# A change to a kernel

A Trainium2 kernel in Tile. Each change is traced through the code before it is run; then its result is given, and at the end why.

## The inputs

From the reference program:

~~~python
D_MODEL = 1024
BATCH = 1
SEQ = 256
DEPTH = 2
N_RET_HEADS = 4
RET_QK_DIM = D_MODEL // N_RET_HEADS
RET_V_DIM = 2 * RET_QK_DIM
RET_QK_TOTAL = N_RET_HEADS * RET_QK_DIM
RET_V_TOTAL = N_RET_HEADS * RET_V_DIM
RET_IN_WIDTH = 2 * RET_QK_TOTAL + 2 * RET_V_TOTAL
RET_CHUNK = 128
ROPE_BASE = 10000.0
POOL_WINDOWS = (2, 4, 8, 16)
POOL_GROUPS = len(POOL_WINDOWS)
POOL_GROUP_WIDTH = D_MODEL // POOL_GROUPS
D_FF = ((8 * D_MODEL // 3 + 255) // 256) * 256
N_EXPERTS = 8
TOP_K = 2
D_FF_EXPERT = 7 * D_MODEL // 2
MOE_BLOCK = 256
N_MOD = 6
EPS = 1e-6
N_A = (DEPTH + 1) // 2
N_B = DEPTH // 2
kernel_name = 'hybrid_retention_pool_moe_adaln'
_drawn_inputs = setup_inputs
def setup_inputs(seed: int = 0) -> dict:
    key = jax.random.key(seed)
    ks = jax.random.split(key, 24)
    f32 = jnp.float32
    nrm = lambda k, shape, s: jax.random.normal(k, shape, f32) * s
    D = D_MODEL
    return {
        'x': nrm(ks[0], (BATCH, SEQ, D), 1.0),
        'c': nrm(ks[1], (BATCH, D), 1.0),
        'ada_w': nrm(ks[2], (DEPTH, D, N_MOD * D), 0.5 * D ** -0.5),
        'ada_b': nrm(ks[3], (DEPTH, N_MOD * D), 0.01),
        'norm_gain': 1.0 + nrm(ks[4], (DEPTH, 2, D), 0.05),
        'ret_w_in': nrm(ks[5], (N_A, D, RET_IN_WIDTH), D ** -0.5),
        'ret_gn_gain': 1.0 + nrm(ks[6], (N_A, RET_V_TOTAL), 0.05),
        'ret_w_out': nrm(ks[7], (N_A, RET_V_TOTAL, D), RET_V_TOTAL ** -0.5),
        'ffn_w_gate': nrm(ks[8], (N_A, D, D_FF), D ** -0.5),
        'ffn_w_up': nrm(ks[9], (N_A, D, D_FF), D ** -0.5),
        'ffn_w_down': nrm(ks[10], (N_A, D_FF, D), D_FF ** -0.5),
        'pool_w': nrm(ks[11], (N_B, POOL_GROUPS, POOL_GROUP_WIDTH, POOL_GROUP_WIDTH), POOL_GROUP_WIDTH ** -0.5),
        'pool_b': nrm(ks[12], (N_B, POOL_GROUPS, POOL_GROUP_WIDTH), 0.01),
        'pool_scale': 1.0 + nrm(ks[13], (N_B, D), 0.1),
        'moe_router': nrm(ks[14], (N_B, D, N_EXPERTS), D ** -0.5),
        'moe_w_gate': nrm(ks[15], (N_B, N_EXPERTS, D, D_FF_EXPERT), D ** -0.5),
        'moe_w_up': nrm(ks[16], (N_B, N_EXPERTS, D, D_FF_EXPERT), D ** -0.5),
        'moe_w_down': nrm(ks[17], (N_B, N_EXPERTS, D_FF_EXPERT, D), D_FF_EXPERT ** -0.5),
        'final_norm_gain': 1.0 + nrm(ks[18], (D,), 0.05),
    }
def setup_inputs(seed=0):
    import zlib
    import numpy as np
    out = dict(_drawn_inputs(seed))
    spreads = {}
    factors = {'ada_b': 3.062, 'ret_gn_gain': 5.315, 'pool_b': 23.048, 'pool_scale': 2.676}
    for name, (base, spread) in spreads.items():
        noise = np.random.default_rng([zlib.crc32(name.encode()), seed]).standard_normal(out[name].shape)
        drawn = base * np.exp(spread * noise) if base else spread * noise
        out[name] = __import__('jax').numpy.asarray(drawn.astype(out[name].dtype))
    for name, factor in factors.items():
        out[name] = (out[name] * factor).astype(out[name].dtype)
    return out
~~~

## The kernel

This version passes the check below. Parts that the changes do not touch are left out, as marked.

~~~python
import math
from collections import deque
from contextlib import ExitStack, contextmanager, nullcontext
import concourse.bass as bass
import concourse.tile as tile
from concourse import mybir
from concourse.bass import ds
from concourse._compat import with_exitstack
F = mybir.dt.float32
R = mybir.dt.float32r
I32 = mybir.dt.int32
AF = mybir.ActivationFunctionType
ALU = mybir.AluOpType
AX = mybir.AxisListType
PSUM = bass.MemoryType.PSUM
SP = mybir.EngineType.SP
P = 128
D = 1024
KD = D // P
T = 256
TB = T // P
EPS = 1e-6
NH = 4
DV = 512
DFF = 2816
NFB = DFF // 256
NE = 8
DFE = 3584
NJ = DFE // 512
WINDOWS = (2, 4, 8, 16)
C_GAIN, C_ADAB, C_PB, C_PS, C_FG, C_GN, C_RT = 0, 32, 128, 136, 144, 152, 168
N_COLS = C_RT + 64
K_ID, K_TRI, K_IOTA, K_LOW, K_DM = 0, 128, 256, 384, 448
K_CS = K_DM + NH * 384
K_BAND = K_CS + 2 * TB * P
N_CONST = K_BAND + 4 * 384
W_FIRST = (8, 4, 0, 2)
W_REST = (5, 9, 1, 3, 6, 10, 7, 11)
N_RAW, N_SPL, N_E8 = 6, 3, 4
HALF = P // 2
N_WIDE = 3
PLACES = (None, 3, 0, 4, 1, 5, 2, 6)
WIDE = tuple(r is None or r < N_WIDE for r in PLACES)
ALWAYS = math.inf
SPARE = ((8, "a8", 2, 2), (11, "kd", 1, 3), (12, "qk", 1, 10), (12, "cb", 1, ALWAYS), (9, "T_l", 1, ALWAYS))
ADA_B, ADA_O, ADA_F = (1, 1, 1, 1, 1, 1, 1, 1), (3, 3, 0, 0), (0, 0, 4, 4, 3, 3, 3, 3, 3, 3, 0)
@with_exitstack
def trunk(ctx, tc, x, cols, c_row, const, ada_0, ada, w_0, w_in, w_out, f_gu, f_dn, pool_w, m_g, m_u, m_d, out):
    nc = tc.nc
    cst = ctx.enter_context(tc.tile_pool(name="cst", bufs=1))
    act = ctx.enter_context(tc.tile_pool(name="act", bufs=1))
    sm = ctx.enter_context(tc.tile_pool(name="sm", bufs=3))
    psA = ctx.enter_context(tc.tile_pool(name="psA", bufs=6, space=PSUM))
    psT = ctx.enter_context(tc.tile_pool(name="psT", bufs=2, space=PSUM))
    def bank():
        return psA.tile([P, 512], F, tag="a", name="bank")
    def tbank():
        return psT.tile([P, 512], F, tag="t", name="tbank")
    def buf(tag, shape, bufs=1, dt=F, name=None):
        return act.tile([P] + shape, dt, tag=tag, name=name or tag, bufs=bufs)
    def w2(shape, name, dt=F):
        return buf("w2", shape, 4, dt, name)
    c1 = act.tile([1, D], F, tag="g_row", name="c1", bufs=1)
    nc.sync.dma_start(c1, c_row)
    xs = cst.tile([P, TB, D], F, name="xs")
    for b in range(TB):
        nc.sync.dma_start(xs[:, b], x[b * P:(b + 1) * P, :])
    kp = cst.tile([P, K_DM], F, name="kp")
    ident = kp[:, K_ID:K_ID + P]
    col = cst.tile([P, N_COLS], F, name="col")
    nc.sync.dma_start(ident, const[:, K_ID:K_ID + P])
    ada_first = act.tile([P, 2048], F, tag="raw", name="raw", bufs=N_RAW)
    nc.sync.dma_start(ada_first, ada_0[0])
    nc.sync.dma_start(col, cols)
    one = cst.tile([P, 1], F, name="one")
    nc.vector.memset(one, 1.0)
    ones = one.to_broadcast([P, P])
    fold = cst.tile([P, HALF], F, name="fold")
    nc.vector.tensor_add(fold, ident[:, 0:HALF], ident[:, HALF:P])
    cb = buf("cb", [2048])[:, :D]
    silu_c = nc.scalar.activation(c1, c1, AF.Silu)
    for h in range(2):
        ps = tbank()
        nc.tensor.matmul(ps, one[0:1].to_broadcast([1, P]), c1[:, 512 * h:512 * (h + 1)], start=True, stop=True)
        nc.vector.tensor_copy(cb[:, 512 * h:512 * (h + 1)], ps)
    def split(hi, lo, src, engine=nc.vector):
        return nc.scalar.activation(hi, src, AF.Copy), engine.tensor_sub(lo, src, hi.bitcast(F))
    @contextmanager
    def behind(*instructions):
        with ExitStack() as s:
            for i in instructions:
                s.enter_context(tc.issue_after(i.ins))
            yield
    ring = deque([("raw", N_RAW, ALWAYS)] * N_RAW)
    def load(src, in_halves=False):
        tag, bufs, uses = ring.popleft()
        if uses > 1:
            ring.append((tag, bufs, uses - 1))
        t = buf(tag, [2048], bufs, name="raw")
        n = 1024 if in_halves else 2048
        for c in range(0, 2048, n):
            nc.sync.dma_start(t[:, c:c + n], src[:, c:c + n])
        return t
    def weights(src, step=2048, held=((), (), (), ()), in_halves=False):
        parts, splits = [], []
        for h in range(0, src.shape[1], 2048):
            t = load(src[:, h:h + 2048], in_halves)
            hi = buf("w_hi", [2048], N_SPL, R)
            lo = buf("w_lo", [2048], N_SPL, R)
            for c in range(0, 2048, step):
                strip = slice(c, c + step)
                with behind(*held[len(splits)]):
                    splits.append(split(hi[:, strip], lo[:, strip], t[:, strip]))
            parts.append((hi, lo))
        def at(c, n=512):
            hi, lo = parts[c // 2048]
            return hi[:, c % 2048:c % 2048 + n], lo[:, c % 2048:c % 2048 + n]
        at.splits = splits
        return at
    def mm3(ps, xh, xl, wh, wl, start, stop):
        nc.tensor.matmul(ps, xh, wh, start=start, stop=False)
        nc.tensor.matmul(ps, xh, wl, start=False, stop=False)
        nc.tensor.matmul(ps, xl, wh, start=False, stop=stop)
    mod = cst.tile([P, 96], F, name="mod")
    def ada_sums(src, ms, w=None):
        if w is None:
            w = load(src)
        for s, m in zip((w[:, :D], w[:, D:]), ms):
            nc.vector.scalar_tensor_tensor(s, s, 1.0, cb, op0=ALU.mult, op1=ALU.mult, accum_out=mod[:, m:m + 1])
    ada_done = 0
    def ada_next(n):
        nonlocal ada_done
        for _ in range(n):
            if ada_done < 40:
                m = 16 + 2 * ada_done
                ada_sums(ada[ada_done], (m, m + 1))
                ada_done += 1
                if m % 8 == 6:
                    s = slice(m - 6, m + 2)
                    nc.vector.tensor_add(mod[:, s], mod[:, s], col[:, C_ADAB + m - 6:C_ADAB + m + 2])
    def mcol(l, m):
        return mod[:, 48 * l + 8 * m:48 * l + 8 * m + 8]
    def row_to(ps, cols4):
        for i in range(4):
            nc.tensor.transpose(ps[:, i * P:(i + 1) * P], cols4[:, i:i + 1].to_broadcast([P, P]), ident)
    def row(r, cols8):
        for h in range(0, KD, 4):
            ps = tbank()
            row_to(ps, cols8[:, h:h + 4])
            nc.scalar.activation(r[:, h * P:(h + 4) * P], ps, AF.Copy)
        return r
    def gain_of(l, i):
        c = C_GAIN + (2 * l + i) * KD
        return col[:, c:c + KD]
    def acol(l, s, gain):
        a = cst.tile([P, KD], F, name=f"acol{l}{s}")
        nc.vector.scalar_tensor_tensor(a, mcol(l, s + 1), 1.0, gain, op0=ALU.add, op1=ALU.mult)
        return a
    def rstd_of(ss, scale, n=1):
        v = sm.tile([P, n], F, tag="var", name="var")
        nc.vector.tensor_scalar(v, ss, scale, EPS, op0=ALU.mult, op1=ALU.add)
        s = sm.tile([P, n], F, tag="sd", name="sd")
        root = nc.scalar.activation(s, v, AF.Sqrt)
        r = sm.tile([P, n], F, tag="rstd", name="rstd")
        nc.vector.reciprocal(r, s)
        return r, root
    def norm_scale(b, junk):
        ss = sm.tile([P, 2], F, tag="ss", name="ss")
        for n in range(2):
            c = slice(512 * n, 512 * (n + 1))
            nc.scalar.activation(junk[:, c], xs[:, b, c], AF.Square, accum_out=ss[:, n:n + 1])
        v = sm.tile([P, 1], F, tag="ssum", name="ssum")
        nc.vector.tensor_add(v, ss[:, 0:1], ss[:, 1:2])
        return rstd_of(v, 1.0 / D)
    def table(func, after):
        t = sm.tile([P, 1], F, tag="tab", name="tab")
        nc.scalar.activation(t, after, func, scale=0.0)
    def normed(xn, b):
        rs, root = norm_scale(b, xn[:, b])
        return root, nc.vector.tensor_scalar_mul(xn[:, b], xs[:, b], rs), rs
    def hT_parts():
        return buf("T_h", [KD, T], dt=R), buf("T_l", [KD, T], dt=R)
    def mod_f(vector, out, ps, a, s, k):
        if vector:
            nc.vector.tensor_scalar(out, ps, a[:, k:k + 1], s[:, k:k + 1], op0=ALU.mult, op1=ALU.add)
        else:
            nc.scalar.activation(out, ps, AF.Identity, scale=a[:, k:k + 1], bias=s[:, k:k + 1])
    def mod_T(hi, lo, ps, a, s, k, vector=False):
        t = w2([ps.shape[1]], "hT_f")
        mod_f(vector, t, ps, a, s, k)
        return split(hi, lo, t)
    def transpose4(src):
        ps = tbank()
        for i in range(4):
            nc.tensor.transpose(ps[:, i * P:(i + 1) * P], src[:, i * P:(i + 1) * P], ident)
        return ps
    def tok(b):
        return slice(b * P, (b + 1) * P)
    with behind(silu_c):
        table(AF.Sqrt, one)
    xn = buf("a8", [TB, D], 2, name="xn")
    for b in range(TB):
        normed(xn, b)
    hh, hl = hT_parts()
    a1 = cst.tile([P, KD], F, name="a1")
    xT = buf("e8", [KD, T], N_E8, name="xT")
    for b in range(TB):
        for g in range(0, KD, 4):
            ps = transpose4(xn[:, b, g * P:(g + 4) * P])
            nc.scalar.activation(xT[:, g:g + 4, tok(b)], ps.rearrange("p (c t) -> p c t", c=4), AF.Copy)
    scale1 = cst.tile([P, KD], F, name="scale1")
    nc.vector.tensor_scalar(scale1, col[:, C_ADAB + 8:C_ADAB + 16], 1.0, None, op0=ALU.add)
    first = [[tbank() for _ in range(TB)]] + [[bank() for _ in range(TB)] for _ in range(3)]
    for k in range(KD):
        ada_sums(ada_0[k], (k, 8 + k), None if k else ada_first)
        nc.gpsimd.tensor_add(mod[:, k:k + 1], mod[:, k:k + 1], col[:, C_ADAB + k:C_ADAB + k + 1])
        nc.vector.scalar_tensor_tensor(a1[:, k:k + 1], mod[:, 8 + k:9 + k], scale1[:, k:k + 1], gain_of(0, 0)[:, k:k + 1],
                                       op0=ALU.add, op1=ALU.mult)
        h_k = mod_T(hh[:, k], hl[:, k], xT[:, k], a1, mod, k)
        at = weights(w_0[k], 1024, held=((), h_k))
        for f in range(4):
            wh, wl = at(512 * f)
            for b in range(TB):
                mm3(first[f][b], hh[:, k, tok(b)], hl[:, k, tok(b)], wh, wl, k == 0, k == KD - 1)
    kd = buf("kd", [K_BAND - K_DM])
# ... lines 226 to 241 left out
    def win_done(f, pss, st):
        if f < 4:
# ... lines 244 to 246 left out
            for b, ps in rotary(pss):
                nc.scalar.activation(d[:, :, tok(b)], ps, AF.Copy)
        else:
            h = f % 4
            if f"vy{h}" not in st:
                st[f"vy{h}"] = buf("a8", [2, TB, DV], 2)
            for b in range(TB):
                if f < 8:
                    nc.scalar.activation(st[f"vy{h}"][:, 0, b], pss[b], AF.Copy)
                else:
                    nc.scalar.activation(st[f"vy{h}"][:, 1, b], pss[b], AF.Silu)
    def scores(h, st):
        ps = tbank()
        i0 = 2 * (h % 2)
        q, k = st["qk"][:, 0], st["qk"][:, 1]
        for i in (i0, i0 + 1):
            nc.tensor.matmul(ps[:, 0:256], k[:, i, 0:P], q[:, i, :], start=(i == i0), stop=(i > i0))
        for i in (i0, i0 + 1):
            nc.tensor.matmul(ps[:, 256:384], k[:, i, P:T], q[:, i, P:T], start=(i == i0), stop=(i > i0))
        s = st[f"s{h}"] = buf("dT", [384], 2, name="sT")
        nc.vector.tensor_mul(s, ps[:, 0:384], kd[:, 384 * h:384 * (h + 1)])
    def attend(h, st):
# ... lines 269 to 272 left out
        mv = sm.tile([P, TB, 2], F, tag="mv", name="mv")
        for b in range(TB):
# ... lines 275 to 278 left out
            bn = sm.tile([P, 6], F, tag="bn", name="bn")
# ... lines 280 to 292 left out
    def residual(b, h, ps, grow):
        c = slice(512 * h, 512 * (h + 1))
        t = w2([512], "res")
        nc.vector.tensor_mul(t, ps, grow[:, c])
        return nc.vector.tensor_add(xs[:, b, c], xs[:, b, c], t)
# ... lines 298 to 302 left out
    after = {0: [(attend, 0)], 2: [(attend, 1)], 4: [(scores, 2), (scores, 3)], 6: [(attend, 2)], 7: [(attend, 3)]}
    for i, f in enumerate(W_REST):
        at = weights(w_in[i])
# ... lines 306 to 318 left out
        at = weights(w_out[h])
        last = h == NH - 1
        steps = [(i, b) for i in range(4) for b in range(TB)]
# ... lines 322 to 350 left out
    def ffn_T(hd):
        ps = tbank().rearrange("p (c t) -> p c t", c=2)
        for b in range(TB):
            for c in range(2):
                nc.tensor.transpose(ps[:, c, tok(b)], hd[:, b, c * P:(c + 1) * P], ident)
        th = buf("dT", [2, 2, T], 2, R, name="dT")
        split(th[:, 0], th[:, 1], ps)
        return th
    def gu_block(j, hd_before):
        at = weights(f_gu[j], **{} if j else dict(step=1024, held=(early, early, late, late)))
# ... lines 361 to 363 left out
        steps = [(b, k) for b in range(TB) for k in range(KD)] if j == 0 else [(b, k) for k in range(KD) for b in range(TB)]
# ... lines 365 to 374 left out
    def down_weights(j):
        return weights(f_dn[:, 2048 * j:2048 * (j + 1)])
    def down_block(j, at, th, c, b):
        for n in range(2):
            wh, wl = at(1024 * c + 512 * n)
            mm3(acc[b][n], th[:, 0, c, tok(b)], th[:, 1, c, tok(b)], wh, wl, j == 0 and c == 0, j == NFB - 1 and c == 1)
    hd = None
    for j in range(NFB):
# ... lines 383 to 390 left out
        if j == 7:
            g_row = row(buf("g_row", [D]), mcol(0, 5))
            gs = cst.tile([P, KD], F, name="gs")
            nc.vector.tensor_mul(gs, mcol(1, 2), col[:, C_PS:C_PS + KD])
            gsb = cst.tile([P, KD], F, name="gsb")
            nc.vector.tensor_mul(gsb, gs, col[:, C_PB:C_PB + KD])
            r = buf("qk", [2, D], name="pool_rows")
            gs_row, gsb_row = row(r[:, 0], gs), row(r[:, 1], gsb)
            a_p, s_p = acol(1, 0, gain_of(1, 0)), mcol(1, 0)
        if j == 9:
            assert ada_done == 40
            a_m, s_m = acol(1, 3, gain_of(1, 1)), mcol(1, 3)
            rt0 = col[:, C_RT:C_RT + NE * KD].rearrange("p (k e) -> p k e", e=NE)
            rt = cst.tile([P, KD, NE], F, name="rt")
            nc.vector.tensor_mul(rt, rt0, a_m.rearrange("p (k o) -> p k o", o=1).to_broadcast([P, KD, NE]))
# ... lines 406 to 409 left out
            lg0 = cst.tile([P, NE], F, name="lg0")
# ... lines 411 to 421 left out
    for b in range(TB):
        for j, at, th in last:
            for c in range(2):
                down_block(j, at, th, c, b)
    xn = buf("T_l", [TB, D], name="xn_p")
    hT = buf("a8", [TB, KD, P], 2, name="hT_p")
    hw = buf("kd", [TB, D], name="hw")
    for b in range(TB):
        for n in range(2):
            residual(b, n, acc[b][n], g_row)
        chain_end = normed(xn, b)[0]
        nc.gpsimd.tensor_add(xs[:, b], xs[:, b], gsb_row)
    xT = []
    def turn_xs(b):
        xT.append(buf("dT", [KD, P], 2, name="xT_r"))
        for g in range(0, KD, 4):
            ps = transpose4(xs[:, b, g * P:(g + 4) * P])
            nc.scalar.activation(xT[b][:, g:g + 4], ps.rearrange("p (c t) -> p c t", c=4), AF.Copy)
    def band(ps, n, rows, src, start, stop):
        for i in range(2):
            g = 2 * n + i
            nc.tensor.matmul(ps[:, 256 * i:256 * (i + 1)], kb[:, 384 * g:384 * (g + 1)][:, rows],
                             src[:, 256 * g:256 * (g + 1)], start=(start and i == 0), stop=(stop and i == 1))
    for b in range(TB):
        pooled = [bank() for _ in range(2)]
# ... lines 447 to 450 left out
        if b:
            for n in range(2):
                band(pooled[n], n, slice(2 * P, 3 * P), hw[:, 0], True, False)
            turn_xs(0)
        for n in range(2):
            ps = bank()
            for g in (2 * n, 2 * n + 1):
                o, o2 = 256 * (g % 2), 512 * (g % 2)
                for i in range(2):
                    nc.tensor.matmul(ps[:, o:o + 256], hT[:, b, 2 * g + i],
                                     wp[:, 1024 * n + o2 + 256 * i:1024 * n + o2 + 256 * (i + 1)], start=(i == 0), stop=(i == 1))
            nc.scalar.activation(hw[:, b, 512 * n:512 * (n + 1)], ps, AF.Copy)
        for n in range(2):
            band(pooled[n], n, slice(b * P, (b + 1) * P), hw[:, b], b == 0, True)
            c = slice(512 * n, 512 * (n + 1))
            nc.vector.tensor_add(xs[:, b, c], xs[:, b, c], pooled[n])
    lg = cst.tile([P, TB, NE], F, name="lg")
    xn = buf("T_h", [TB, D], name="xn_m")
    turn_xs(1)
    rs = []
    for b in range(TB):
        rs.append(normed(xn, b)[2])
        ps = tbank()
        for k in range(KD):
            nc.tensor.matmul(ps[0:NE, 0:P], rt[:, k], xT[b][:, k], start=(k == 0), stop=(k == KD - 1))
        lT = act.tile([NE, P], F, tag="ohT", name="lT", bufs=2)
        nc.scalar.activation(lT, ps[0:NE, 0:P], AF.Copy)
        ps = tbank()
        turned = nc.tensor.transpose(ps[:, 0:NE], lT, ident[0:NE, 0:NE])
        nc.vector.scalar_tensor_tensor(lg[:, b], ps[:, 0:NE], rs[b], lg0, op0=ALU.mult, op1=ALU.add)
    def small(shape, name):
        return cst.tile([P] + shape, F, name=name)
    lg_j = lg.rearrange("p b (o e) -> p b o e", o=1).to_broadcast([P, TB, NE, NE])
    lg_e = lg.rearrange("p b (e o) -> p b e o", o=1).to_broadcast([P, TB, NE, NE])
    above = small([TB, NE, 2, NE], "above")
    gt, eq = above[:, :, :, 0], above[:, :, :, 1]
    low = kp[:, K_LOW:K_LOW + 64].rearrange("p (o e j) -> p o e j", o=1, e=NE).to_broadcast([P, TB, NE, NE])
    nc.vector.tensor_tensor(eq, lg_j, lg_e, op=ALU.is_equal)
    nc.vector.tensor_tensor(gt, lg_j, lg_e, op=ALU.is_gt)
    nc.vector.tensor_mul(eq, eq, low)
    sel = small([TB, NE], "sel")
    nc.vector.tensor_reduce(sel, above.rearrange("p b e i j -> p b e (i j)"), axis=AX.X, op=ALU.add)
    nc.vector.tensor_scalar(sel, sel, 2.0, None, op0=ALU.is_lt)
    n_blocks = NE * NJ
    expert = [0] + [None] * (NE - 1)
    def sources():
        def rows(a, i):
            p, j = divmod(i, NJ)
            if p == 0:
                return a[j * P:(j + 1) * P, :]
            if expert[p] is None:
                expert[p] = nc.values_load(place_i[0:1, PLACES[p]:PLACES[p] + 1], engines=[SP], min_val=1, max_val=NE - 1,
                                           skip_runtime_bounds_check_because="a permutation of 1 to 7")
            return a[ds((expert[p] * NJ + j) * P, P), :]
        for i in range(n_blocks + 2):
            if i < n_blocks:
                yield rows(m_g, i)
                yield rows(m_u, i)
            if i > 1:
                yield rows(m_d, i - 2)
    srcs = sources()
    once = [ring[i][:2] + (1,) for i in range(2)]
    ring.rotate(-2)
    for place, *spare in SPARE:
        ring.insert(place, tuple(spare))
    ring.extendleft(reversed(once))
    with behind(chain_end):
        coming = weights(next(srcs), 1024)
    ps = tbank()
    wh, _ = coming(0)
    with behind(turned):
        for _ in range(8):
            nc.tensor.matmul(ps, wh[:, 0:P], wh, start=True, stop=True)
    ps = tbank()
    tri = kp[:, K_TRI:K_TRI + P]
    nc.tensor.matmul(ps[:, 0:8], tri, sel[:, 0], start=True, stop=True)
    nc.tensor.matmul(ps[:, 8:16], tri, sel[:, 1], start=True, stop=False)
    nc.tensor.matmul(ps[:, 8:16], ones, sel[:, 0], start=False, stop=True)
    slot = small([TB, NE], "slot")
    nc.vector.tensor_copy(slot, ps[:, 0:16].rearrange("p (b e) -> p b e", b=TB))
    iota = kp[:, K_IOTA:K_IOTA + P]
    def gating():
        mx = small([TB], "mx")
        nc.vector.tensor_reduce(mx, lg, axis=AX.X, op=ALU.max)
        gate = small([TB, NE], "gate")
        bc = lambda a: a.rearrange("p (b o) -> p b o", o=1).to_broadcast([P, TB, NE])
        nc.vector.tensor_sub(gate, lg, bc(mx))
        nc.scalar.activation(gate, gate, AF.Exp)
        nc.vector.tensor_mul(gate, gate, sel)
        den = small([TB], "den")
        nc.vector.tensor_reduce(den, gate, axis=AX.X, op=ALU.add)
        nc.vector.reciprocal(den, den)
        nc.vector.tensor_mul(gate, gate, bc(den))
        return gate, row(buf("g_row", [D], name="g2_row"), mcol(1, 5))
    def ordering():
        N = NE - 1
        ps = tbank()
        for b in range(TB):
            nc.tensor.matmul(ps[:, 0:NE], ones, sel[:, b], start=(b == 0), stop=(b == TB - 1))
        cnt = small([NE], "cnt")
        nc.vector.tensor_copy(cnt, ps[:, 0:NE])
        cj = cnt[:, 1:].rearrange("p (o j) -> p o j", o=1).to_broadcast([P, N, N])
        ce = cnt[:, 1:].rearrange("p (e o) -> p e o", o=1).to_broadcast([P, N, N])
        over = small([N, 2, N], "over")
        nc.vector.tensor_tensor(over[:, :, 1], cj, ce, op=ALU.is_equal)
        nc.vector.tensor_tensor(over[:, :, 0], cj, ce, op=ALU.is_gt)
        lower = kp[:, K_LOW:K_LOW + 64].rearrange("p (e j) -> p e j", e=NE)[:, 1:, 1:]
        nc.vector.tensor_mul(over[:, :, 1], over[:, :, 1], lower)
        rank = small([N], "rank")
        nc.vector.tensor_reduce(rank, over.rearrange("p e i j -> p e (i j)"), axis=AX.X, op=ALU.add)
        at = small([N, N], "at")
        nc.vector.tensor_tensor(at, rank.rearrange("p (o e) -> p o e", o=1).to_broadcast([P, N, N]),
                                iota[:, 0:N].rearrange("p (r o) -> p r o", o=1).to_broadcast([P, N, N]), op=ALU.is_equal)
        part = small([N, N], "part")
        def take(a, out):
            nc.vector.tensor_mul(part, at, a.rearrange("p (o e) -> p o e", o=1).to_broadcast([P, N, N]))
            nc.vector.tensor_reduce(out, part, axis=AX.X, op=ALU.add)
        place = small([N], "place")
        take(iota[:, 1:NE], place)
        place_i = cst.tile([P, N], I32, name="place_i")
        nc.vector.tensor_copy(place_i, place)
        placed = []
        for name, a in (("slot", slot), ("sel", sel), ("gate", gate)):
            t = small([TB, N], name + "_p")
            for b in range(TB):
                take(a[:, b, 1:], t[:, b])
            placed.append(t)
        room = small([NE], "room")
        nc.vector.memset(room[:, 0:1], float(P))
        nc.vector.tensor_scalar(room[:, 1:], rank, float(N_WIDE), float(HALF), op0=ALU.is_lt, op1=ALU.mult)
        nc.vector.tensor_scalar(room[:, 1:], room[:, 1:], float(HALF), None, op0=ALU.add)
        more = small([NE], "more")
        nc.vector.tensor_sub(more, cnt, room)
        most = small([1], "most")
        nc.vector.tensor_reduce(most, more, axis=AX.X, op=ALU.max)
        nc.vector.tensor_scalar(most, most, 0.0, None, op0=ALU.max)
        most_i = cst.tile([P, 1], I32, name="most_i")
        nc.vector.tensor_copy(most_i, most)
        return place_i, placed, room, most_i
    def one_hot(slots, sels, narrow):
        oh = buf("oh", [TB, P])
        for b in range(TB):
            if narrow:
                nc.vector.tensor_scalar(oh[:, b].rearrange("p (o s) -> p o s", o=2),
                                        iota[:, 0:HALF].rearrange("p (o s) -> p o s", o=1).to_broadcast([P, 2, HALF]),
                                        slots[b], sels[b], op0=ALU.is_equal, op1=ALU.mult)
            else:
                nc.vector.tensor_scalar(oh[:, b], iota, slots[b], sels[b], op0=ALU.is_equal, op1=ALU.mult)
        return oh
    def prepare(slots, sels, narrow=False, quick=False):
        oh = one_hot(slots, sels, narrow)
        xe = buf("a8", [KD, 2, HALF] if narrow else [2, KD, P], 2, R, name="xe")
        ohT = buf("ohT", [T], 2, R)
        ns = HALF if narrow else P
        per = 512 // ns
        def gather(n):
            ps = tbank()
            t = w2([per, ns], "xe_f")
            for i in range(per):
                c = slice(P * (per * n + i), P * (per * n + i + 1))
                for b in range(TB):
                    nc.tensor.matmul(ps[:, i * ns:(i + 1) * ns], xn[:, b, c], oh[:, b, 0:ns], start=(b == 0), stop=(b == TB - 1))
            for i in range(per):
                mod_f(quick and i % 2, t[:, i], ps[:, i * ns:(i + 1) * ns], a_m, s_m, per * n + i)
            if narrow:
                split(xe[:, :, 0], xe[:, :, 1], t)
            else:
                split(xe[:, 0, per * n:per * (n + 1)], xe[:, 1, per * n:per * (n + 1)], t)
        def back():
            ps = tbank()
            for b in range(TB):
                nc.tensor.transpose(ps[:, tok(b)], oh[:, b], ident)
            nc.scalar.activation(ohT, ps[:, 0:T], AF.Copy)
        return xe, ohT, [lambda n=n: gather(n) for n in range(KD // per)] + [back]
    def mm2(ps, x, wh, wl, start, stop):
        nc.tensor.matmul(ps, x, wh, start=start, stop=False)
        nc.tensor.matmul(ps, x, wl, start=False, stop=stop)
    def up(at, xe, narrow=False):
        ps = bank()
        for k in range(KD):
            wh, wl = at(512 * k)
            if narrow:
                mm2(ps, xe[:, k], wh, wl, k == 0, k == KD - 1)
            else:
                mm3(ps, xe[:, 0, k], xe[:, 1, k], wh, wl, k == 0, k == KD - 1)
        return ps
    def hidden(pg, pu):
        sg = w2([512], "sg")
        nc.scalar.activation(sg, pg, AF.Silu)
        hd = w2([512], "moe_h")
        nc.vector.tensor_mul(hd, pu, sg)
        return hd
    def moe_T(hd):
        ps = transpose4(hd)
        th = buf("dT", [2, 4, P], 2, R, name="dT")
        split(th[:, 0], th[:, 1], ps.rearrange("p (c t) -> p c t", c=4))
        return th
    def take_out(ps, name):
        t = w2([512], name)
        nc.scalar.activation(t, ps, AF.Copy)
        return t
    def fold_T(gu):
        ps = tbank().rearrange("p (g c t) -> p g c t", g=2, c=4)
        for i, a in enumerate(gu):
            for c in range(4):
                nc.tensor.matmul(ps[:, i, c], a[:, c * P:(c + 1) * P], fold, start=True, stop=True)
        sg = w2([4, HALF], "sg_n")
        nc.scalar.activation(sg, ps[:, 0], AF.Silu)
        hd = w2([4, HALF], "h_n")
        nc.vector.tensor_mul(hd, ps[:, 1], sg)
        th = buf("dT", [4, 2, HALF], 2, R, name="dT")
        split(th[:, :, 0], th[:, :, 1], hd)
        return th
    def down(at, th, ye, first, last, narrow=False):
        for c in range(4):
            for n in range(2):
                wh, wl = at(1024 * c + 512 * n)
                if narrow:
                    mm2(ye[n], th[:, c], wh, wl, first and c == 0, last and c == 3)
                else:
                    mm3(ye[n], th[:, 0, c], th[:, 1, c], wh, wl, first and c == 0, last and c == 3)
    def combine(ye, ohT, gates, g2_row, last=False):
        yp = buf("kd", [1 if last else 2, D], dt=F if last else R, name="yp")
        def take(n):
            c = slice(512 * n, 512 * (n + 1))
            t = yp[:, 0, c] if last else w2([512], "y_g")
            nc.vector.tensor_mul(t, ye[n], g2_row[:, c])
            if not last:
                split(yp[:, 0, c], yp[:, 1, c], t)
        def give(n, b):
            c = slice(512 * n, 512 * (n + 1))
            ps = tbank()
            if last:
                nc.tensor.matmul(ps, ohT[:, tok(b)].bitcast(F), yp[:, 0, c], start=True, stop=True)
            else:
                nc.tensor.matmul(ps, ohT[:, tok(b)], yp[:, 0, c], start=True, stop=False)
                nc.tensor.matmul(ps, ohT[:, tok(b)], yp[:, 1, c], start=False, stop=True)
            nc.vector.scalar_tensor_tensor(xs[:, b, c], ps, gates[b], xs[:, b, c], op0=ALU.mult, op1=ALU.add)
        return [lambda: take(0), lambda: (give(0, 0), take(1)), lambda: give(0, 1), lambda: give(1, 0), lambda: give(1, 1)]
    pick = lambda a, e: [a[:, b, e:e + 1] for b in range(TB)]
    ready = {0: prepare(pick(slot, 0), pick(sel, 0), quick=True)}
    for run in ready[0][2]:
        run()
    def behind_next():
        return behind(*coming.splits[len(coming.splits) // 2]) if coming else nullcontext()
    def advance():
        nonlocal coming
        at, src = coming, next(srcs, None)
        coming = None if src is None else weights(src)
        return at
    steps = []
    def step():
        if steps:
            steps.pop(0)()
    def turned_of(i, parts):
        return fold_T(parts) if WIDE[i // NJ] is False else moe_T(parts)
    def picked(a, placed, p):
        return pick(a, 0) if p == 0 else pick(placed, PLACES[p])
    outs, ths = {}, {}
    def down_of(i):
        p, j = divmod(i, NJ)
        if j == 0:
            outs[p] = [bank(), bank()]
        down(advance(), ths.pop(i), outs[p], j == 0, j == NJ - 1, not WIDE[p])
        if j == NJ - 1 and p < NE - 1:
            steps.extend(combine(outs[p], ready[p][1], picked(gate, gate_p, p), g2_row))
    mid = None
    for i in range(n_blocks):
        p, j = divmod(i, NJ)
        wide = WIDE[p]
        pg = up(advance(), ready[p][0], not wide)
        with behind_next():
            if not wide:
                g_out = take_out(pg, "g_out")
            if i:
                ths[i - 1] = turned_of(i - 1, mid)
            step()
        pu = up(advance(), ready[p][0], not wide)
        with behind_next():
            mid = hidden(pg, pu) if wide else (g_out, take_out(pu, "u_out"))
            step()
        if i > 1:
            down_of(i - 2)
        if i == 0:
            gate, g2_row = gating()
            place_i, (slot_p, sel_p, gate_p), room, most_i = ordering()
        if i == n_blocks - 8:
            f_row = row(buf("qk", [D], name="f_row"), col[:, C_FG:C_FG + KD])
        if j == 5 and p + 1 < NE:
            ready[p + 1] = prepare(pick(slot_p, PLACES[p + 1]), pick(sel_p, PLACES[p + 1]), not WIDE[p + 1])
            steps += ready[p + 1][2]
    ths[n_blocks - 1] = turned_of(n_blocks - 1, mid)
    down_of(n_blocks - 2)
    while steps:
        step()
    last = coming
    down_of(n_blocks - 1)
    steps += combine(outs[NE - 1], ready[NE - 1][1], picked(gate, gate_p, NE - 1), g2_row, True)
    with behind(last.splits[-1][0]):
        table(AF.Sqrt, xs[:, 0, 0:1])
    while steps:
        step()
    def finish():
        for b in range(TB):
            o = buf("a8", [D], 2, name="o")
            rs, _ = norm_scale(b, o)
            for c in (slice(0, 512), slice(512, 1024)):
                nc.vector.scalar_tensor_tensor(o[:, c], xs[:, b, c], rs, f_row[:, c], op0=ALU.mult, op1=ALU.mult)
                nc.sync.dma_start(out[b * P:(b + 1) * P, c], o[:, c])
    finish()
    most = nc.values_load(most_i[0:1, 0:1], min_val=0, max_val=T,
                          skip_runtime_bounds_check_because="a count of 256 tokens at most")
    with tc.If(most > 0):
        slot2 = cst.tile([P, TB, NE], F, name="slot2")
        nc.vector.tensor_sub(slot2, slot, room.rearrange("p (o e) -> p o e", o=1).to_broadcast([P, TB, NE]))
        with tc.For_i(0, NE, 1) as e:
            se = sm.tile([P, TB, 1], F, tag="slot_e", name="slot_e")
            nc.vector.tensor_copy(se, slot2[:, :, ds(e, 1)])
            ge = sm.tile([P, TB, 1], F, tag="gate_e", name="gate_e")
            nc.vector.tensor_copy(ge, gate[:, :, ds(e, 1)])
            sl = sm.tile([P, TB, 1], F, tag="sel_e", name="sel_e")
            nc.vector.tensor_copy(sl, sel[:, :, ds(e, 1)])
            xe, ohT, steps = prepare([se[:, b] for b in range(TB)], [sl[:, b] for b in range(TB)])
            for step in steps:
                step()
            ye = [bank(), bank()]
            for j in range(NJ):
                at = ds((e * NJ + j) * P, P)
                hd = hidden(up(weights(m_g[at, :]), xe), up(weights(m_u[at, :]), xe))
                down(weights(m_d[at, :]), moe_T(hd), ye, j == 0, j == NJ - 1)
            for step in combine(ye, ohT, [ge[:, b] for b in range(TB)], g2_row):
                step()
        finish()
def _constants():
# ... lines 785 to 791 left out
    t = np.arange(T)
    for g, w in enumerate(WINDOWS):
        m = ((t[None, :] >= t[:, None]) & (t[None, :] - t[:, None] < w)) / np.minimum(t + 1, w)[None, :].astype(np.float64)
        m = m - np.eye(T)
        o = K_BAND + 384 * g
# ... lines 797 to 799 left out
    for h in range(NH):
        lg = np.log1p(-np.exp2(-5.0 - h))
        d = t[None, :] - t[:, None]
        m = np.where(d >= 0, np.exp(lg * np.maximum(d, 0)), 0.0) * 256 ** -0.5
        o = K_DM + 384 * h
# ... lines 805 to 807 left out
    inv = f32(10000.0) ** (-np.arange(half, dtype=f32) / f32(half))
    ang = (t.astype(f32)[:, None] * inv[None, :]).astype(np.float64)
    for b in range(TB):
        o = K_CS + 2 * P * b
# ... lines 812 to 814 left out
def _layout(i):
    import numpy as np
    A = {n: np.asarray(a) for n, a in i.items()}
    def cols(a):
        return np.ascontiguousarray(a.reshape(-1, P).T)
    def tiles(w, width):
        kk, n = w.shape[0] // P, w.shape[1] // width
        return w.reshape(kk, P, n, width).transpose(2, 1, 0, 3)
# ... lines 823 to 842 left out
def kernel(**inputs):
# ... lines 844 to 847 left out
    for name, a in _layout(inputs).items():
        arrays[f"in_{name}_dram"] = a
        args.append(nc.dram_tensor(f"in_{name}_dram", a.shape, mybir.dt.from_np(a.dtype), kind="ExternalInput").ap())
    args.append(nc.dram_tensor("out_0_dram", (T, D), F, kind="ExternalOutput").ap())
# ... lines 852 to 856 left out
~~~

## The check

Each version is built for the chip and then run in the instruction-level simulator with its race detector on. The run must end, and the outputs must be finite and agree with the reference within bounds. A version can fail by a data race, a semaphore race, a deadlock, NaN or inf, wrong values, a read of memory that it has not written, or a refusal by the build. The simulator fills memory that was never written with NaN and refuses most reads of bytes that still belong to an earlier tile. Tile gives a tile its slot at its first write; tiles of one tag take their slots in the order in which the code first writes them, while other ready work may be reordered; a deadlock over slots is found when the kernel is built.

## Change 1, to the kernel above

~~~diff
--- before.py
+++ after.py
@@ -36,11 +36,14 @@
 N_CONST = K_BAND + 4 * 384
 W_FIRST = (8, 4, 0, 2)
 W_REST = (5, 9, 1, 3, 6, 10, 7, 11)
-N_RAW, N_SPL, N_E8 = 6, 3, 4
+N_RAW, N_SPL, N_E8, N_OHT = 6, 3, 4, 4
 HALF = P // 2
 N_WIDE = 3
-PLACES = (None, 3, 0, 4, 1, 5, 2, 6)
-WIDE = tuple(r is None or r < N_WIDE for r in PLACES)
+WIDE = tuple(0 < p <= N_WIDE for p in range(NE))
+_wide = iter([(p, j) for p in range(1, N_WIDE + 1) for j in range(NJ)])
+_narrow = iter([(p, j) for p in range(N_WIDE + 1, NE) for j in range(NJ)])
+BLOCKS = [(0, j) for j in range(NJ)] + [next(_wide if t % 7 in (0, 2, 4) else _narrow) for t in range(7 * NJ)]
+assert len(set(BLOCKS)) == NE * NJ and BLOCKS[-1] == (NE - 1, NJ - 1)
 ALWAYS = math.inf
 SPARE = ((8, "a8", 2, 2), (11, "kd", 1, 3), (12, "qk", 1, 10), (12, "cb", 1, ALWAYS), (9, "T_l", 1, ALWAYS))
 ADA_B, ADA_O, ADA_F = (1, 1, 1, 1, 1, 1, 1, 1), (3, 3, 0, 0), (0, 0, 4, 4, 3, 3, 3, 3, 3, 3, 0)
@@ -83,8 +86,8 @@
         ps = tbank()
         nc.tensor.matmul(ps, one[0:1].to_broadcast([1, P]), c1[:, 512 * h:512 * (h + 1)], start=True, stop=True)
         nc.vector.tensor_copy(cb[:, 512 * h:512 * (h + 1)], ps)
-    def split(hi, lo, src, engine=nc.vector):
-        return nc.scalar.activation(hi, src, AF.Copy), engine.tensor_sub(lo, src, hi.bitcast(F))
+    def split(hi, lo, src):
+        return nc.scalar.activation(hi, src, AF.Copy), nc.vector.tensor_sub(lo, src, hi.bitcast(F))
     @contextmanager
     def behind(*instructions):
         with ExitStack() as s:
@@ -213,7 +216,7 @@
     first = [[tbank() for _ in range(TB)]] + [[bank() for _ in range(TB)] for _ in range(3)]
     for k in range(KD):
         ada_sums(ada_0[k], (k, 8 + k), None if k else ada_first)
-        nc.gpsimd.tensor_add(mod[:, k:k + 1], mod[:, k:k + 1], col[:, C_ADAB + k:C_ADAB + k + 1])
+        nc.scalar.activation(mod[:, k:k + 1], mod[:, k:k + 1], AF.Identity, bias=col[:, C_ADAB + k:C_ADAB + k + 1])
         nc.vector.scalar_tensor_tensor(a1[:, k:k + 1], mod[:, 8 + k:9 + k], scale1[:, k:k + 1], gain_of(0, 0)[:, k:k + 1],
                                        op0=ALU.add, op1=ALU.mult)
         h_k = mod_T(hh[:, k], hl[:, k], xT[:, k], a1, mod, k)
@@ -430,7 +433,7 @@
         for n in range(2):
             residual(b, n, acc[b][n], g_row)
         chain_end = normed(xn, b)[0]
-        nc.gpsimd.tensor_add(xs[:, b], xs[:, b], gsb_row)
+        nc.vector.tensor_add(xs[:, b], xs[:, b], gsb_row)
     xT = []
     def turn_xs(b):
         xT.append(buf("dT", [KD, P], 2, name="xT_r"))
@@ -473,7 +476,7 @@
         ps = tbank()
         for k in range(KD):
             nc.tensor.matmul(ps[0:NE, 0:P], rt[:, k], xT[b][:, k], start=(k == 0), stop=(k == KD - 1))
-        lT = act.tile([NE, P], F, tag="ohT", name="lT", bufs=2)
+        lT = act.tile([NE, P], F, tag="ohT", name="lT", bufs=N_OHT)
         nc.scalar.activation(lT, ps[0:NE, 0:P], AF.Copy)
         ps = tbank()
         turned = nc.tensor.transpose(ps[:, 0:NE], lT, ident[0:NE, 0:NE])
@@ -482,7 +485,7 @@
         return cst.tile([P] + shape, F, name=name)
     lg_j = lg.rearrange("p b (o e) -> p b o e", o=1).to_broadcast([P, TB, NE, NE])
     lg_e = lg.rearrange("p b (e o) -> p b e o", o=1).to_broadcast([P, TB, NE, NE])
-    above = small([TB, NE, 2, NE], "above")
+    above = buf("oh", [TB, NE, 2, NE], name="above")
     gt, eq = above[:, :, :, 0], above[:, :, :, 1]
     low = kp[:, K_LOW:K_LOW + 64].rearrange("p (o e j) -> p o e j", o=1, e=NE).to_broadcast([P, TB, NE, NE])
     nc.vector.tensor_tensor(eq, lg_j, lg_e, op=ALU.is_equal)
@@ -495,11 +498,11 @@
     expert = [0] + [None] * (NE - 1)
     def sources():
         def rows(a, i):
-            p, j = divmod(i, NJ)
+            p, j = BLOCKS[i]
             if p == 0:
                 return a[j * P:(j + 1) * P, :]
             if expert[p] is None:
-                expert[p] = nc.values_load(place_i[0:1, PLACES[p]:PLACES[p] + 1], engines=[SP], min_val=1, max_val=NE - 1,
+                expert[p] = nc.values_load(place_i[0:1, p - 1:p], engines=[SP], min_val=1, max_val=NE - 1,
                                            skip_runtime_bounds_check_because="a permutation of 1 to 7")
             return a[ds((expert[p] * NJ + j) * P, P), :]
         for i in range(n_blocks + 2):
@@ -551,17 +554,18 @@
         nc.vector.tensor_copy(cnt, ps[:, 0:NE])
         cj = cnt[:, 1:].rearrange("p (o j) -> p o j", o=1).to_broadcast([P, N, N])
         ce = cnt[:, 1:].rearrange("p (e o) -> p e o", o=1).to_broadcast([P, N, N])
-        over = small([N, 2, N], "over")
+        tmp = buf("oh", [4 * N * N], name="tmp")
+        over = tmp[:, 0:2 * N * N].rearrange("p (e i j) -> p e i j", e=N, i=2)
         nc.vector.tensor_tensor(over[:, :, 1], cj, ce, op=ALU.is_equal)
         nc.vector.tensor_tensor(over[:, :, 0], cj, ce, op=ALU.is_gt)
         lower = kp[:, K_LOW:K_LOW + 64].rearrange("p (e j) -> p e j", e=NE)[:, 1:, 1:]
         nc.vector.tensor_mul(over[:, :, 1], over[:, :, 1], lower)
         rank = small([N], "rank")
         nc.vector.tensor_reduce(rank, over.rearrange("p e i j -> p e (i j)"), axis=AX.X, op=ALU.add)
-        at = small([N, N], "at")
+        at = tmp[:, 2 * N * N:3 * N * N].rearrange("p (r e) -> p r e", r=N)
         nc.vector.tensor_tensor(at, rank.rearrange("p (o e) -> p o e", o=1).to_broadcast([P, N, N]),
                                 iota[:, 0:N].rearrange("p (r o) -> p r o", o=1).to_broadcast([P, N, N]), op=ALU.is_equal)
-        part = small([N, N], "part")
+        part = tmp[:, 3 * N * N:].rearrange("p (r e) -> p r e", r=N)
         def take(a, out):
             nc.vector.tensor_mul(part, at, a.rearrange("p (o e) -> p o e", o=1).to_broadcast([P, N, N]))
             nc.vector.tensor_reduce(out, part, axis=AX.X, op=ALU.add)
@@ -576,7 +580,7 @@
                 take(a[:, b, 1:], t[:, b])
             placed.append(t)
         room = small([NE], "room")
-        nc.vector.memset(room[:, 0:1], float(P))
+        nc.vector.memset(room[:, 0:1], float(HALF))
         nc.vector.tensor_scalar(room[:, 1:], rank, float(N_WIDE), float(HALF), op0=ALU.is_lt, op1=ALU.mult)
         nc.vector.tensor_scalar(room[:, 1:], room[:, 1:], float(HALF), None, op0=ALU.add)
         more = small([NE], "more")
@@ -597,13 +601,15 @@
             else:
                 nc.vector.tensor_scalar(oh[:, b], iota, slots[b], sels[b], op0=ALU.is_equal, op1=ALU.mult)
         return oh
-    def prepare(slots, sels, narrow=False, quick=False):
-        oh = one_hot(slots, sels, narrow)
-        xe = buf("a8", [KD, 2, HALF] if narrow else [2, KD, P], 2, R, name="xe")
-        ohT = buf("ohT", [T], 2, R)
+    def prepare(xe, slots, sels, narrow=False, quick=False):
+        oh = None
+        ohT = buf("ohT", [T], N_OHT, R)
         ns = HALF if narrow else P
         per = 512 // ns
         def gather(n):
+            nonlocal oh
+            if n == 0:
+                oh = one_hot(slots, sels, narrow)
             ps = tbank()
             t = w2([per, ns], "xe_f")
             for i in range(per):
@@ -686,9 +692,11 @@
                 nc.tensor.matmul(ps, ohT[:, tok(b)], yp[:, 0, c], start=True, stop=False)
                 nc.tensor.matmul(ps, ohT[:, tok(b)], yp[:, 1, c], start=False, stop=True)
             nc.vector.scalar_tensor_tensor(xs[:, b, c], ps, gates[b], xs[:, b, c], op0=ALU.mult, op1=ALU.add)
-        return [lambda: take(0), lambda: (give(0, 0), take(1)), lambda: give(0, 1), lambda: give(1, 0), lambda: give(1, 1)]
+        return [lambda: (take(0), take(1))] + [lambda n=n, b=b: give(n, b) for n in range(2) for b in range(TB)]
     pick = lambda a, e: [a[:, b, e:e + 1] for b in range(TB)]
-    ready = {0: prepare(pick(slot, 0), pick(sel, 0), quick=True)}
+    xe_n = buf("a8", [2, KD, 2, HALF], 2, R, name="xe_n")
+    xe_of = lambda p: buf("a8", [2, KD, P], 2, R, name="xe") if WIDE[p] else xe_n[:, (p > 0) * (p + 1) % 2]
+    ready = {0: prepare(xe_of(0), pick(slot, 0), pick(sel, 0), True, True)}
     for run in ready[0][2]:
         run()
     def behind_next():
@@ -698,25 +706,30 @@
         at, src = coming, next(srcs, None)
         coming = None if src is None else weights(src)
         return at
-    steps = []
+    steps, first_steps = [], []
     def step():
-        if steps:
-            steps.pop(0)()
+        if first_steps or steps:
+            (first_steps or steps).pop(0)()
     def turned_of(i, parts):
-        return fold_T(parts) if WIDE[i // NJ] is False else moe_T(parts)
+        return moe_T(parts) if WIDE[BLOCKS[i][0]] else fold_T(parts)
     def picked(a, placed, p):
-        return pick(a, 0) if p == 0 else pick(placed, PLACES[p])
+        return pick(a, 0) if p == 0 else pick(placed, p - 1)
     outs, ths = {}, {}
     def down_of(i):
-        p, j = divmod(i, NJ)
+        p, j = BLOCKS[i]
         if j == 0:
             outs[p] = [bank(), bank()]
         down(advance(), ths.pop(i), outs[p], j == 0, j == NJ - 1, not WIDE[p])
         if j == NJ - 1 and p < NE - 1:
+            while steps:
+                steps.pop(0)()
             steps.extend(combine(outs[p], ready[p][1], picked(gate, gate_p, p), g2_row))
+            steps.pop(0)()
+    def prepare_next(p):
+        ready[p] = prepare(xe_of(p), pick(slot_p, p - 1), pick(sel_p, p - 1), not WIDE[p])
+        first_steps.extend(ready[p][2])
     mid = None
-    for i in range(n_blocks):
-        p, j = divmod(i, NJ)
+    for i, (p, j) in enumerate(BLOCKS):
         wide = WIDE[p]
         pg = up(advance(), ready[p][0], not wide)
         with behind_next():
@@ -728,17 +741,21 @@
         pu = up(advance(), ready[p][0], not wide)
         with behind_next():
             mid = hidden(pg, pu) if wide else (g_out, take_out(pu, "u_out"))
+            if p == 0 and j == 4:
+                prepare_next(1)
+            if p == 0 and j == 5:
+                prepare_next(N_WIDE + 1)
+            if wide and j == NJ - 1 and p < N_WIDE or not wide and j == 4 and N_WIDE < p < NE - 1:
+                prepare_next(p + 1)
             step()
         if i > 1:
             down_of(i - 2)
+            step()
         if i == 0:
             gate, g2_row = gating()
             place_i, (slot_p, sel_p, gate_p), room, most_i = ordering()
         if i == n_blocks - 8:
             f_row = row(buf("qk", [D], name="f_row"), col[:, C_FG:C_FG + KD])
-        if j == 5 and p + 1 < NE:
-            ready[p + 1] = prepare(pick(slot_p, PLACES[p + 1]), pick(sel_p, PLACES[p + 1]), not WIDE[p + 1])
-            steps += ready[p + 1][2]
     ths[n_blocks - 1] = turned_of(n_blocks - 1, mid)
     down_of(n_blocks - 2)
     while steps:
@@ -770,7 +787,8 @@
             nc.vector.tensor_copy(ge, gate[:, :, ds(e, 1)])
             sl = sm.tile([P, TB, 1], F, tag="sel_e", name="sel_e")
             nc.vector.tensor_copy(sl, sel[:, :, ds(e, 1)])
-            xe, ohT, steps = prepare([se[:, b] for b in range(TB)], [sl[:, b] for b in range(TB)])
+            xe, ohT, steps = prepare(buf("a8", [2, KD, P], 2, R, name="xe"), [se[:, b] for b in range(TB)],
+                                     [sl[:, b] for b in range(TB)])
             for step in steps:
                 step()
             ye = [bank(), bank()]
~~~

### Trace

1. The hunks, in order.
   - Constants: `N_OHT` = 4, `PLACES` gone, `WIDE` by position, new `BLOCKS` order.
   - `split` loses `engine`.
   - The `mod` bias add moves from gpsimd to ScalarE, and the `xs` add of `gsb_row` to VectorE.
   - `lT` and `ohT` share tag "ohT" with 4 slots.
   - `above` and the new `tmp` (over, at, part) move to tag "oh".
   - `rows` uses `BLOCKS` and `place_i` column p-1.
   - `room[:, 0]` becomes 64.
   - `prepare` takes `xe` and defers `one_hot` to `gather(0)`.
   - `combine` does both takes in one step.
   - `xe_n` is one a8 tile of two halves.
   - `first_steps` goes ahead of `steps`, `down_of` flushes, and `prepare_next` has new triggers.
   - The overflow loop passes its own `xe`.

2. `BLOCKS`. Of t = 0..48, residues 0, 2, 4 give 21 wide blocks (3 experts x 7) and the other 28 are narrow (4 x 7). Neither iterator runs dry. t = 48 has residue 6, so the last block is (7, 6) and the assert holds. Block 7 is (1,0), 8 is (4,0), 9 is (1,1).

3. Does the load order still match consumption? `sources` yields g, u and then d of i-2. The loop calls `advance` for g, u and `down_of(i - 2)`, all through `BLOCKS[i]`. The order agrees through the two final downs. `place_i` is written in `ordering()` at i = 0, and p = 1's first row is requested at the end of block 6.

4. Do the roles agree? `place` column r holds the expert of rank r, `room` is wide for rank < 3, and `WIDE` holds for p = 1..3, which are ranks 0..2 through p-1. Expert 0 is narrow with room 64. Should it have more than 64 tokens, `more` is positive and the overflow loop subtracts the same `room`. Values stay consistent.

5. Two "a8" slots. Two raw loads also use the tag. The ring becomes raw x 6, e8 x 4, a8, T_l, raw x 2, kd, cb, qk, then raw again, so a8 falls to load 11 (first half of u2) and load 26 (second half of d2). A weights call is two loads, so these are issued in blocks 2 and 4. `xe_n` is first written by `prepare` 0, before both, and keeps one slot. Load 11, load 26 and then p = 1's `xe` (gather in block 4) take the other in turn. Each earlier reader is already emitted. p = 2's `xe` is first written in block (1,6) after `pu = up(...)`, the last reader of p = 1's. No slot cycle.

6. The halves of `xe_n`. `(p > 0) * (p + 1) % 2` groups as a product and then a modulus: p = 0, 4, 5, 6, 7 give 0, 1, 0, 1, 0. p = 5 overwrites half 0 long after expert 0's last up, and p = 6 is prepared at (5,4), after all ups of p = 4. Size is 2 x 8 x 2 x 64 x 4 = 8192 bytes, equal to the wide `xe`. `xe_n[:, half]` is [P, KD, 2, HALF], the shape the narrow code indexes.

7. Is each `xe` complete before use? At block 4 `prepare_next(1)` queues gather, gather, back; one step runs after `pu`, one after the down, and back runs in block 5. There `prepare_next(4)` adds gather and back, which run after `pu` and the down. Blocks 7 and 8 use them. In the middle, (1,6) is t = 14 and (2,0) is t = 16: both gathers run within t = 14's block and back in the next. Narrow preparation at j = 4 leaves two more narrow blocks. Complete every time.

8. The single "oh" slot. `above` is reduced into `sel` before `prepare` 0 writes `oh`. All of expert 0's steps, the transposes included, run before `ordering()` writes `tmp` at i = 0. Later `oh` tiles are written only in `gather(0)`, and `first_steps` is FIFO, so the preceding back is already emitted. Inside `tmp`, 0:98, 98:147 and 147:196 are disjoint, and each is written before it is read. Were `one_hot` still eager, (1,6) followed by a narrow j = 4 could conflict; the assignment under `if n == 0` closes that.

9. "ohT" slots. At most two wide and two narrow are held at once, for instance 1, 2, 4, 5. Expert 0's gives follow its combine in block 8 and finish before p = 5's back in block 15 or 16. Four slots suffice; the two `lT` tiles are gone early.

10. PSUM. `psA` has 6 banks: two output pairs plus `pg` and `pu` makes 6. Would an old pair overlap a new one? `steps.pop(0)()` right after `combine` emits both takes, which read both banks, before the next `outs[p] = [bank(), bank()]` of that stream. `pg` and `pu` leave through `take_out` or `hidden`, held behind splits whose w_hi slots are freed by the up emitted before. `pg`, `pu` and each output of a pair own their banks, so no start flag among them clears another's bits.

11. "kd" and "w2". The third kd raw load is load 44, in d5, issued in block 7. The first `yp` is written in block 8. Before any new `yp`, `while steps: steps.pop(0)()` emits the old gives. For w2, a narrow `mid` holds two tiles and the two `y_g` make four. Later, `g_out` plus `mid` plus `sg` is four, and `h_n` takes a slot freed by the fold matmuls.

12. Moved operations. `nc.scalar.activation(..., AF.Identity, bias=...)` adds the same column in place; the Trainium skill's ScalarE page gives func(scale * in + bias) with bias as a per-partition pointer. The VectorE add on `xs` has legal SBUF operands. Tile orders both. Whether a left-out line calls `split` with `engine=` is not shown.

13. Space. "ohT" grows by 2048 bytes. `above` (1024), `over` (392), `at` (196) and `part` (196) leave, or 1808 unpadded; with 32-byte padding about 1888 leaves, a net growth near 160 bytes. The printed tiles sum to about 227,968 against 229,376 (224 KiB). The skill's SBUF page puts usable space at about 208 KiB after descriptor scratch, which the passing version already exceeds by this sum, so more than that must be available here. At most about 1.4 KiB remains, less any descriptor scratch and whatever left-out lines allocate.

14. The tail. Expert 3's last block is i = 53, so its combine comes at i = 55 and is drained by `while steps: step()` before expert 7's. `first_steps` is empty by then. The overflow loop gets a full [2, KD, P] `xe` and runs gather 0 first, so `oh` is set. f_row sits in "qk" after that ring entry's ten uses, unchanged.

15. Weighing. No access is left unordered and no slot waits on itself. The riskiest new access is the wide `xe` sharing its a8 slot with load 26 and its predecessor, closed by calling `prepare_next` after `pu = up(advance(), ready[p][0], not wide)`. The remaining doubts are the 160 bytes and an unseen `split` caller. The forecast is a pass.

Verdict before the run: it passes the check (chance of passing: 86 in 100).

### Result

The version passed the check. It also gave the right result on a Trainium2 chip.

## Why change 1 passed

A near version deadlocked:

~~~text
DeadlockException: Deadlock detected!
Tile bank_6168 (needed by I-6169, InstMatmult from kernel.py::124) is waiting for a slot of tag 'a' of pool 'psA' (bufs=6); all of that tag's slots are held by bank_4572, bank_4573, bank_4688, bank_4689, bank_6123, bank_6124.
Tile w_hi_6164 (needed by I-6166, InstActivation from kernel.py::90) is waiting for a slot of tag 'w_hi' (without tag= or offset=, a tile's tag is its name) of pool 'act' (bufs=3); all of that tag's slots are held by w_hi_6130, w_hi_6136, w_hi_6158.
[cut]
~~~

From that version to this one:

~~~diff
--- before.py
+++ after.py
@@ -693,5 +693,5 @@
                 nc.tensor.matmul(ps, ohT[:, tok(b)], yp[:, 1, c], start=False, stop=True)
             nc.vector.scalar_tensor_tensor(xs[:, b, c], ps, gates[b], xs[:, b, c], op0=ALU.mult, op1=ALU.add)
-        return [lambda: take(0), lambda: (give(0, 0), take(1)), lambda: give(0, 1), lambda: give(1, 0), lambda: give(1, 1)]
+        return [lambda: (take(0), take(1))] + [lambda n=n, b=b: give(n, b) for n in range(2) for b in range(TB)]
     pick = lambda a, e: [a[:, b, e:e + 1] for b in range(TB)]
     xe_n = buf("a8", [2, KD, 2, HALF], 2, R, name="xe_n")
@@ -722,5 +722,8 @@
         down(advance(), ths.pop(i), outs[p], j == 0, j == NJ - 1, not WIDE[p])
         if j == NJ - 1 and p < NE - 1:
+            while steps:
+                steps.pop(0)()
             steps.extend(combine(outs[p], ready[p][1], picked(gate, gate_p, p), g2_row))
+            steps.pop(0)()
     def prepare_next(p):
         ready[p] = prepare(xe_of(p), pick(slot_p, p - 1), pick(sel_p, p - 1), not WIDE[p])
@@ -739,7 +742,14 @@
         with behind_next():
             mid = hidden(pg, pu) if wide else (g_out, take_out(pu, "u_out"))
+            if p == 0 and j == 4:
+                prepare_next(1)
+            if p == 0 and j == 5:
+                prepare_next(N_WIDE + 1)
+            if wide and j == NJ - 1 and p < N_WIDE or not wide and j == 4 and N_WIDE < p < NE - 1:
+                prepare_next(p + 1)
             step()
         if i > 1:
             down_of(i - 2)
+            step()
         if i == 0:
             gate, g2_row = gating()
@@ -747,10 +757,4 @@
         if i == n_blocks - 8:
             f_row = row(buf("qk", [D], name="f_row"), col[:, C_FG:C_FG + KD])
-        if p == 0 and j == 4:
-            prepare_next(1)
-        if p == 0 and j == 5:
-            prepare_next(N_WIDE + 1)
-        if wide and j == NJ - 1 and p < N_WIDE or not wide and j == 4 and N_WIDE < p < NE - 1:
-            prepare_next(p + 1)
     ths[n_blocks - 1] = turned_of(n_blocks - 1, mid)
     down_of(n_blocks - 2)
~~~

Interleaving two experts keeps two output pairs open: four of the six "a" banks, leaving two for `pg` and `pu`. Here a finished pair must therefore be read before the first `up` after its stream opens the next can get a bank. `down_of` guarantees this: it drains `steps`, appends `combine(...)`, and its `steps.pop(0)()` at once emits `(take(0), take(1))`, the only readers of that pair.

The tightest place is expert 4's end. Block 19 is (4, 6), so its down and both takes come in block 21. Block 22 opens `outs[5]` for block 20, (5, 0), and block 23 is wide, (2, 0).

In the near version block 21 only queued the takes, and `prepare_next(2)` at that block's end put three `first_steps` ahead. Block 22 spent its two steps on gathers while opening `outs[5]`. Block 23's `up` then needed a bank before any take was emitted. The message fits: three pairs (4572/4573, 4688/4689, 6123/6124) hold all six slots, and the waiting matmul is the first one of `mm3`, a wide expert. Likely these are the pairs of experts 1, 4 and 5; the message does not name them. The six-slot rule comes from the code and the message.

The trace in hindsight. Step 10 decided it: it counts two pairs plus `pg` and `pu` as six banks and cites `steps.pop(0)()` as emitting both takes before the next pair opens, which is the protection that the near version lacked. Step 15 nevertheless ranked the `xe` slot as the riskiest place.

Step 8 is false in "(1,6) followed by a narrow j = 4 could conflict": (1, 6) is t = 14 and its steps finish in t = 15, while the next narrow j = 4 is (5, 4) at t = 20.

The result settles step 13's space doubt, since the version builds and ran on a chip, and step 12's doubt about a left-out `split` caller. Step 13's 227,968-byte sum counts the printed tiles alone; left-out allocations are outside it.

To carry over. When a change interleaves two accumulation streams, count the banks held by each stream's open and finished outputs, and check in emission order that a finished pair's last reader comes before that stream's next pair is opened.
